# A change to a kernel

A Trainium2 kernel in Tile. Each change is traced through the code before it is run; then its result is given, and at the end why.

## The inputs

From the reference program:

~~~python
D_MODEL = 2048
BATCH = 1
SEQ = 256
DEPTH = 1
HEAD_DIM = 128
N_MEM = 256
GRID_W = 64
DIL_PAIRS = ((128, 1), (512, 4), (2048, 16))
A_HEADS_PER_GROUP = 2
A_HEADS = A_HEADS_PER_GROUP * len(DIL_PAIRS)
A_BLOCK = 64
B_Q_HEADS = 6
B_KV_HEADS = 2
B_QBLOCK = 128
ROPE_THETA = 10000.0
C_HEADS = 4
N_BRANCH = 3
REL_BUCKETS = 32
REL_MAX_DIST = 1024
D_FF = -(-8 * D_MODEL // (3 * 256)) * 256
EPS = 1e-6
NEG = -1e30
A_W = A_HEADS * HEAD_DIM
A_OUT_W = A_HEADS_PER_GROUP * HEAD_DIM
B_QW = B_Q_HEADS * HEAD_DIM
B_KVW = B_KV_HEADS * HEAD_DIM
C_W = C_HEADS * HEAD_DIM
IN_SPLITS = (A_W, A_W, A_W, B_QW, B_KVW, B_KVW, C_W, N_BRANCH * D_MODEL)
IN_W = sum(IN_SPLITS)
kernel_name = "hybrid_gated_dilated_gqa_mem_encoder"
_drawn_inputs = setup_inputs
def setup_inputs(seed: int = 0) -> dict:
    key = jax.random.key(seed)
    ks = jax.random.split(key, 24)
    f32 = jnp.float32
    def w(k, shape, fan_in):
        return jax.random.normal(k, shape, f32) * (fan_in ** -0.5)
    def gain(k, shape):
        return 1.0 + 0.05 * jax.random.normal(k, shape, f32)
    Dp = DEPTH
    return {
        "x": jax.random.normal(ks[0], (BATCH, SEQ, D_MODEL), f32),
        "mem": jax.random.normal(ks[1], (BATCH, N_MEM, D_MODEL), f32),
        "rel_bias": 0.5 * jax.random.normal(ks[2], (REL_BUCKETS, A_HEADS), f32),
        "g_mix": gain(ks[3], (Dp, D_MODEL)),
        "w_in": w(ks[4], (Dp, D_MODEL, IN_W), D_MODEL),
        "g_qa": gain(ks[5], (Dp, HEAD_DIM)),
        "g_ka": gain(ks[6], (Dp, HEAD_DIM)),
        "g_qb": gain(ks[7], (Dp, HEAD_DIM)),
        "g_kb": gain(ks[8], (Dp, HEAD_DIM)),
        "g_mem": gain(ks[9], (Dp, D_MODEL)),
        "w_mem_kv": w(ks[10], (Dp, D_MODEL, 2 * C_W), D_MODEL),
        "g_qc": gain(ks[11], (Dp, HEAD_DIM)),
        "g_kc": gain(ks[12], (Dp, HEAD_DIM)),
        "w_br_a": w(ks[13], (Dp, A_OUT_W, D_MODEL), A_OUT_W),
        "w_br_b": w(ks[14], (Dp, B_QW, D_MODEL), B_QW),
        "w_br_c": w(ks[15], (Dp, C_W, D_MODEL), C_W),
        "w_o": w(ks[16], (Dp, D_MODEL, D_MODEL), D_MODEL),
        "g_ffn": gain(ks[17], (Dp, D_MODEL)),
        "w_ffn_in": w(ks[18], (Dp, D_MODEL, 2 * D_FF), D_MODEL),
        "w_ffn_out": w(ks[19], (Dp, D_FF, D_MODEL), D_FF),
    }
def setup_inputs(seed=0):
    import zlib
    import numpy as np
    out = dict(_drawn_inputs(seed))
    spreads = {}
    factors = {'g_mix': 6.194,
     'g_qa': 8.0,
     'g_ka': 8.0,
     'g_qb': 8.0,
     'g_kb': 8.0,
     'g_mem': 8.0,
     'g_qc': 8.0,
     'g_kc': 8.0,
     'g_ffn': 8.0}
    for name, (base, spread) in spreads.items():
        noise = np.random.default_rng([zlib.crc32(name.encode()), seed]).standard_normal(out[name].shape)
        drawn = base * np.exp(spread * noise) if base else spread * noise
        out[name] = __import__('jax').numpy.asarray(drawn.astype(out[name].dtype))
    for name, factor in factors.items():
        out[name] = (out[name] * factor).astype(out[name].dtype)
    return out
~~~

## The kernel

This version passes the check below.

~~~python
import math
from contextlib import ExitStack
import numpy as np
import concourse.bass as bass
import concourse.tile as tile
from concourse import mybir
from concourse.masks import make_identity
from concourse._compat import with_exitstack
F32 = mybir.dt.float32
F32R = mybir.dt.float32r
I32 = mybir.dt.int32
AF = mybir.ActivationFunctionType
ALU = mybir.AluOpType
AX = mybir.AxisListType
P = 128
S = 256
T = S // P
D = 2048
KT = D // P
HD = 128
DFF = 5632
NC = 512
KF = DFF // P
PK = 2
AHEAD = 4
HEAD_GAINS = ("qa", "ka", "qb", "kb", "qc", "kc")
HEAD_LAG, SM_LAG, EVAC_LAG, PV_LAG = 5, 6, 3, 2
EPS = 1e-6
SCALE = 1.0 / math.sqrt(HD)
NEG = -1e30
A_HEADS, B_HEADS, B_KV, C_HEADS = 6, 6, 2, 4
DILS = ((64, 1), (64, 4), (64, 16))
BUCKETS, MAX_DIST = 32, 1024
GRID_W, THETA = 64, 10000.0
RELS = 2 * S - 1
_OFF = {"qa": 0, "ka": 6, "va": 12, "qb": 18, "kb": 24, "vb": 26, "qc": 28}
SLOTS = [(s[:2], int(s[2])) for s in """
    qc0 qc1 qc2 qc3  kb0 qb0 qb1 qb2  kb1 qb3 qb4 vb0  qb5 vb1 va0 va2
    ka0 ka2 ka4 qa0  qa2 qa4 ka1 ka3  ka5 qa1 qa3 qa5  va4 va1 va3 va5""".split()]
MEM_SLOTS = [("kc", _i) for _i in range(4)] + [("vc", _i) for _i in range(4)]
STEPS = "d0 D0 d4 D4 f1 d5 g1 D5 h1 f2 g2 d6 h2 f3 g3 h3 p0 p2 D6 q0 q2 d7 D7".split()
STEPS_GATE = "d0 D0 d4 D4 f1 d5 g1 D5 h1 f2 g2 d6 h2 f3 g3 h3 p0 p2 D6 q0 q2 d7 D7".split()
STEPS_FFN = "d0 D0 d1 D1 d4 D4 f2 d5 g2 D5 h2 f3 d6 g3 h3 p0 D6 q0 d7 D7".split()
STEPS_O = "d0 D0 d1 D1 f2 d4 g2 D4 h2 d5 f3 D5 g3 d6 h3 p0 D6 q0 d7 D7".split()
STEPS_OUT = "d0 D0 d1 D1 d2 D2 f6 d3 g6 D3 h6 f7 d4 g7 h7 p0 D4 q0 d5 D5".split()
STEPS_LAST = "d0 f2 D0 g2 d1 h2 f3 D1 g3 d4 h3 p0 D4 q0 d5 D5".split()
STEPS_OUT2 = "d0 f5 D0 g5 d1 h5 f6 D1 g6 d2 h6 f7 D2 g7 d3 h7 p0 p2 D3 q0 q2 d4 D4".split()
class InOrder:
    class _Engine:
        def __init__(self, owner, engine):
            self.owner, self.engine = owner, engine
        def __getattr__(self, name):
            op = getattr(self.engine, name)
            def issue(*args, **kw):
                ins = op(*args, **kw)
                if self.owner.on:
                    self.owner.tc.keep_in_program_order(ins)
                return ins
            return issue
    def __init__(self, tc):
        self.tc, self.on, self.before = tc, False, {}
        for name in ("tensor", "sync"):
            setattr(self, name, self._Engine(self, getattr(tc.nc, name)))
        for name in ("vector", "scalar", "gpsimd"):
            setattr(self, name, getattr(tc.nc, name))
    def follow(self, ins):
        if self.on:
            last = self.before.get(ins.ins.engine)
            if last is not None:
                self.tc.add_manual_dep(ins.ins, last, mybir.DependencyInfo(mybir.DependencyClass.NoSync,
                                                                           mybir.DependencyReason.DATA),
                                       reason="follow")
            self.before[ins.ins.engine] = ins.ins.name
@with_exitstack
def encoder_block(ctx: ExitStack, tc: tile.TileContext, a: dict, out: bass.AP):
    nc = InOrder(tc)
    const = ctx.enter_context(tc.tile_pool(name="const", bufs=1))
    small = ctx.enter_context(tc.tile_pool(name="small", bufs=4))
    wp = ctx.enter_context(tc.tile_pool(name="wp", bufs=4))
    rp = ctx.enter_context(tc.tile_pool(name="rp", bufs=6, side="right"))
    big = ctx.enter_context(tc.tile_pool(name="big", bufs=11, side="right"))
    mid = ctx.enter_context(tc.tile_pool(name="mid", bufs=5, side="right"))
    dram = ctx.enter_context(tc.tile_pool(name="dram", bufs=1, space=bass.MemoryType.DRAM))
    heads = ExitStack()
    early = heads.enter_context(tc.tile_pool(name="early", bufs=1))
    small.tile([P, 16], F32, name="fill", bufs=1)
    psum = ctx.enter_context(tc.tile_pool(name="psum", bufs=4, space=bass.MemoryType.PSUM))
    def s8(shape, name, dt=F32R, pool=None):
        return (pool or big).tile(shape, dt, name=name, tag="s8")
    def s4(shape, name, dt=F32):
        return mid.tile(shape, dt, name=name, tag="s4")
    def bank(name, tag="at"):
        return psum.tile([P, NC], F32, name=name, tag=tag)
    def split(hi, lo, src, scale=None):
        if scale is None:
            nc.scalar.activation(hi, src, AF.Copy)
            nc.vector.tensor_sub(lo, src, hi.bitcast(F32))
        else:
            nc.scalar.activation(hi, src, AF.Copy, scale=scale)
            nc.vector.scalar_tensor_tensor(lo, src, scale, hi.bitcast(F32), op0=ALU.mult, op1=ALU.subtract)
    def rsqrt(v, shape):
        y = small.tile(shape, F32, name="rs_y")
        h = small.tile(shape, I32, name="rs_h")
        nc.vector.tensor_scalar(h, v.bitcast(I32), 1, None, op0=ALU.logical_shift_right)
        nc.vector.tensor_scalar(y.bitcast(I32), h, -1.0, float(0x5F3759DF), op0=ALU.mult, op1=ALU.add)
        for _ in range(3):
            t = small.tile(shape, F32, name="rs_t")
            y2 = small.tile(shape, F32, name="rs_y")
            nc.vector.scalar_tensor_tensor(t, y, -0.5, y, op0=ALU.mult, op1=ALU.mult)
            nc.vector.tensor_mul(t, t, v)
            nc.vector.scalar_tensor_tensor(y2, t, 1.5, y, op0=ALU.add, op1=ALU.mult)
            y = y2
        return y
    def row_scale(ss, r):
        v = small.tile([P, T], F32, name="rs_v")
        nc.vector.tensor_scalar(v, ss, 1.0 / D, EPS, op0=ALU.mult, op1=ALU.add)
        y = rsqrt(v, [P, T])
        nc.vector.tensor_copy(r[:, 0], y)
        nc.vector.tensor_mul(r[:, 1], y, y)
    side, now = [], [0]
    def advance(job):
        try:
            lag = next(job[1])
            job[0] = now[0] + (lag or 1)
            return lag is not None
        except StopIteration:
            side.remove(job)
            return True
    def start(steps):
        job = [0, steps]
        side.append(job)
        advance(job)
    def tick():
        now[0] += 1
        for job in list(side):
            if job[0] <= now[0] and advance(job):
                break
    def urgent(steps):
        while True:
            with tc.high_priority():
                try:
                    lag = next(steps)
                except StopIteration:
                    return
            yield lag
    def finish():
        while side:
            tick()
    loads, spare = [0], []
    def load(src, k0, nk, parts=1):
        loads[0] += 1
        raw = (spare[0] if spare and loads[0] % 4 == 0 else rp).tile([P, PK, NC], F32, name="raw")
        c = k0 % PK * NC
        for k in range(0, nk, nk // parts):
            n = nk // parts
            nc.sync.dma_start(out=raw[:, k:k + n].rearrange("p k n -> p (k n)"),
                              in_=src[k0 // PK][:, c + k * NC:c + (k + n) * NC])
        return raw
    def product(src, lhs, nk, head=(), beside={}):
        ps = [bank("mm", "mm") for _ in range(T)]
        k0 = 0
        while k0 < nk:
            n = head[0] if head else min(PK, nk - k0)
            head = head[1:]
            if k0 in beside:
                start(beside[k0])
            lhs(k0)
            raw = load(src, k0, n)
            hi = wp.tile([P, PK, NC], F32R, name="whi", bufs=4)
            lo = wp.tile([P, PK, NC], F32R, name="wlo", bufs=4)
            split(hi[:, :n], lo[:, :n], raw[:, :n])
            for i in range(n):
                k = k0 + i
                xh, xl = lhs(k)
                for t in range(T):
                    c = slice(t * P, (t + 1) * P)
                    nc.tensor.matmul(ps[t], lhsT=xh[:, c], rhs=hi[:, i], start=(k == 0), stop=False)
                    nc.tensor.matmul(ps[t], lhsT=xh[:, c], rhs=lo[:, i], start=False, stop=False)
                    nc.tensor.matmul(ps[t], lhsT=xl[:, c], rhs=hi[:, i], start=False, stop=(k == nk - 1))
                tick()
            k0 += n
        return ps
    def load_T(src, g, tag):
        tiles = [s8([P, 4, 2, S], tag) for _ in range(KT // 4)]
        raws, have = {}, set()
        def get(k, fetch=False):
            k0 = k // 2 * 2
            tl = tiles[k // 4]
            if k0 not in raws:
                raws[k0] = early.tile([P, 2, S], F32, name="rawT", bufs=4)
                nc.sync.dma_start(out=raws[k0], in_=src[k0 // 2].rearrange("p (k s) -> p k s", s=S))
            if not fetch and k0 not in have:
                have.add(k0)
                for i in range(k0, k0 + 2):
                    split(tl[:, i % 4, 0], tl[:, i % 4, 1], raws[k0][:, i - k0], g[:, i:i + 1])
            return tl[:, k % 4, 0], tl[:, k % 4, 1]
        return get
    known = set()
    def row_sums(src, r, pace, name):
        ss = small.tile([P, T, 2], F32, name="rss", bufs=1)
        for t in range(T):
            for h in range(2):
                rows = s4([P, D // 2], "rows")
                nc.sync.dma_start(out=rows, in_=src[t * P:(t + 1) * P, h * (D // 2):(h + 1) * (D // 2)])
                yield pace
                nc.scalar.activation(rows, rows, AF.Square, accum_out=ss[:, t, h:h + 1])
        sr = small.tile([P, T], F32, name="ss", bufs=1)
        nc.vector.tensor_reduce(sr, ss, axis=AX.X, op=ALU.add)
        row_scale(sr, r)
        known.add(name)
    def transposed(src, dst, g=None, lag=1, also=None):
        for h in range(2):
            if h:
                yield lag
            tp = bank("tp", "mm" if h and nc.on else "at")
            for k in range(2):
                for t in range(T):
                    nc.tensor.transpose(tp[:, k * S + t * P:k * S + (t + 1) * P],
                                        src[t][:, (2 * h + k) * P:(2 * h + k + 1) * P], ident)
            if g is None:
                d = dst(2 * h, 2)
                split(d[0], d[1], tp.rearrange("p (k s) -> p k s", s=S))
                if also:
                    full = s4([P, 4, P], "ffull")
                    nc.scalar.activation(full, tp.rearrange("p (b s) -> p b s", s=P), AF.Copy)
                    also(h, full)
            else:
                for k in range(2):
                    d = dst(2 * h + k, 1)
                    split(d[0], d[1], tp[:, k * S:(k + 1) * S], g(2 * h + k))
    gT = const.tile([P, 3, KT], F32, name="gT")
    nc.scalar.dma_start(out=gT, in_=a["g_rows"])
    ident = const.tile([P, P], F32, name="ident")
    make_identity(tc.nc, ident)
    idle = bank("idle", "mm")
    for _ in range(11):
        nc.tensor.matmul(idle[:, :P], lhsT=ident, rhs=ident, start=True, stop=True)
    two = const.tile([P, 2], F32, name="two")
    nc.vector.memset(two[:, :1], 1.0)
    nc.scalar.activation(two[:, 1:], two[:, :1], AF.Copy)
    gh = early.tile([P, 6, HD], F32, name="gh")
    rope = early.tile([P, 2, T, HD // 2], F32, name="rope")
    turns = early.tile([P, 2, 2, T, HD], F32, name="turns")
    relb = const.tile([P, A_HEADS], F32, name="relb")
    def constants():
        v = a["g_heads"]
        nc.sync.dma_start(out=gh, in_=bass.AP(tensor=v.tensor, offset=v.offset, ap=[[0, P], [HD, 6], [1, HD]]))
        yield 1
        nc.sync.dma_start(out=rope, in_=a["rope"])
        nc.vector.memset(relb[:64], NEG)
        nc.sync.dma_start(out=relb[:BUCKETS], in_=a["rel_bias"])
        yield 4
        for i, name in enumerate(("qb", "kb")):
            g = gh[:, HEAD_GAINS.index(name)].rearrange("p (d c) -> p d c", c=2)
            for c in range(2):
                to = [turns[:, i, w].rearrange("p t (d c) -> p t d c", c=2)[:, :, :, c] for w in range(2)]
                of = [g[:, :, k].unsqueeze(1).broadcast_to([P, T, HD // 2]) for k in (c, 1 - c)]
                nc.vector.tensor_mul(to[0], rope[:, 0], of[0])
                nc.vector.scalar_tensor_tensor(to[1], rope[:, 1], 2.0 * c - 1.0, of[1], op0=ALU.mult, op1=ALU.mult)
    def hold(n, steps):
        yield n
        yield from steps
    def fetch(get, pace):
        for k in range(0, KT, 2):
            get(k)
            yield pace
    bias = []
    def biases():
        tiles = [s8([P, 3, T, S], f"bias{i}", F32) for i in range(2)]
        bias.extend(tiles)
        yield 4
        for g in range(3):
            oneh, ones = s4([P, NC], "oneh"), s4([P, NC], "ones", F32R)
            nc.sync.dma_start(out=oneh[:64], in_=a["onehot"][:, g])
            yield 3
            nc.scalar.activation(ones[:64], oneh[:64], AF.Copy)
            rep = small.tile([P, P], F32, name="rep", bufs=1)
            reps = small.tile([P, 2, P], F32R, name="reps", bufs=1)
            for i in range(2):
                nc.vector.tensor_copy(rep[:64, 64 * i:64 * i + 64],
                                      relb[:64, 2 * g + i:2 * g + i + 1].to_broadcast([64, 64]))
            ps = bank("bias_ps")
            split(reps[:64, 0], reps[:64, 1], rep[:64])
            for i in range(2):
                nc.tensor.matmul(ps, lhsT=reps[:64, i], rhs=ones[:64], start=(i == 0), stop=(i == 1))
            row = s4([P, RELS], "row")
            nc.scalar.activation(row, ps[:, :RELS], AF.Copy)
            flat = dram.tile([P, RELS], F32, name=f"flat{g}")
            nc.sync.dma_start(out=flat, in_=row)
            yield 2
            for i in range(2):
                for h in range(2):
                    nc.sync.dma_start(out=tiles[i][64 * h:64 * h + 64, g],
                                      in_=bass.AP(tensor=flat.tensor,
                                                  offset=flat.offset + 64 * i * RELS + S - 1 - P * (T - 1) - 64 * h,
                                                  ap=[[RELS - 1, 64], [P, T], [1, S]]))
            yield 1
    count, more = [0], []
    def halves(*srcs):
        count[0] += 1
        pool, n = (more[0], 1) if more and count[0] % 5 == 0 else (wp, 4)
        hi = pool.tile([P, PK, NC], F32R, name="whi", bufs=n)
        lo = pool.tile([P, PK, NC], F32R, name="wlo", bufs=n)
        n = 0
        for v in srcs:
            v = v.unsqueeze(1) if len(v.shape) == 2 else v
            o = slice(n, n + v.shape[1])
            nc.follow(nc.scalar.activation(hi[:, o], v, AF.Copy))
            due.append((lo[:, o], v, hi[:, o].bitcast(F32)))
            n += v.shape[1]
        return hi, lo
    due = []
    def low(n):
        while len(due) > n:
            nc.follow(nc.vector.tensor_sub(*due.pop(0)))
    def pair(src, lhs, order, done, forms=None, operand=None, parts=None):
        those = [int(o[1:]) for o in order if o[0] == "f"]
        seven = len(those)
        left = {"X": 3 * seven}
        for o in order:
            for b in {"f": "Y", "g": "WZ", "h": "V", "d": "YV" * 2, "D": "ZQ" * 2}.get(o[0], ""):
                left[b] = left.get(b, 0) + 1
        ps, tl = {}, {}
        if seven:
            t2 = s8([P, seven, NC], "t2", F32)
            t3 = s8([P, seven, NC], "t3", F32)
        def mul(b, st, hi, lo):
            first = b not in ps
            if first:
                ps[b] = bank("mm" + b, "at" if b in "XYZ" else "mm")
            left[b] -= 1
            chain = b == "X"
            stop = left[b] == 0 or chain and left[b] % seven == 0
            nc.tensor.matmul(ps[b], lhsT=st[0], rhs=hi, start=first, stop=False, skip_group_check=chain)
            nc.tensor.matmul(ps[b], lhsT=st[0], rhs=lo, start=False, stop=False, skip_group_check=chain)
            nc.tensor.matmul(ps[b], lhsT=st[1], rhs=hi, start=False, stop=stop, skip_group_check=chain)
        def at(k, t):
            h, l = lhs(k)
            return h[:, t * P:(t + 1) * P], l[:, t * P:(t + 1) * P]
        def copy(to, b):
            with tc.high_priority():
                nc.scalar.activation(tl[to[0]][:, to[1]], ps[b], AF.Copy)
        def sums(c):
            if not seven or parts:
                return [ps[b] for b in ("YV", "ZQ")[c]]
            to = tl["AB"[c]]
            for t in range(T):
                nc.vector.tensor_add(to[:, t], ps[("YV", "ZQ")[c][t]], to[:, t])
            return to
        def whole(u, c):
            def ready():
                if operand and c == 0:
                    operand(2 * u, True)
                parts = 2 if operand and u + c == 0 else 1
                raw = load((src(u, c),), 0, PK, parts)
                if operand and c == 0:
                    operand(2 * u)
                elif operand and 2 * u + 2 < KT:
                    operand(2 * u + 2, True)
                hi, lo = halves(*(raw[:, k] for k in range(PK)) if parts == 2 else (raw,))
                def products():
                    for t in range(T):
                        for k in range(2):
                            mul(("YV", "ZQ")[c][t], at(2 * u + k, t), hi[:, k], lo[:, k])
                return products
            return ready
        held, begun = {}, set()
        def fetch_both(u):
            b2, b1 = (load((src(u, c),), 0, PK) for c in (1, 0))
            nc.gpsimd.dma_start(out=b2[:, 0], in_=src(u, 0)[:, :NC], accum_op=ALU.add)
            held[u] = b1, b2
        def first(u):
            def ready():
                b1, b2 = held[u]
                hi, lo = halves(b1)
                def products():
                    mul("X", at(2 * u, 0), hi[:, 0], lo[:, 0])
                    mul("Y", at(2 * u + 1, 0), hi[:, 1], lo[:, 1])
                    if left["X"] == 2 * seven:
                        tl["A"], tl["B"] = s4([P, 2, NC], "SA"), s4([P, 2, NC], "SB")
                        copy(("A", 0), "X")
                return products
            return ready
        def second(u):
            def ready():
                b1, b2 = held[u]
                s2, s3 = t2[:, those.index(u)], t3[:, those.index(u)]
                nc.follow(nc.vector.tensor_add(s2, b2[:, 0], b2[:, 1]))
                nc.follow(nc.vector.tensor_sub(s3, s2, b1[:, 0]))
                hi, lo = halves(b2)
                def products():
                    mul("W", forms(u, 0), hi[:, 0], lo[:, 0])
                    mul("Z", forms(u, 2), hi[:, 1], lo[:, 1])
                    if left["W"] == 0:
                        copy(("B", 1), "W")
                return products
            return ready
        def third(u):
            def ready():
                b1 = held.pop(u)[0]
                nc.follow(nc.vector.tensor_add(b1[:, 1], t2[:, those.index(u)], b1[:, 1]))
                hi, lo = halves(b1[:, 1])
                return lambda: mul("V", at(2 * u + 1, 1), hi[:, 0], lo[:, 0])
            return ready
        def rest(o, v):
            tt, f = (t2, 1) if o == "p" else (t3, 3)
            n = min(2, seven - v)
            def ready():
                hi, lo = halves(tt[:, v:v + n])
                def products():
                    for i in range(n):
                        mul("X", forms(those[v + i], f), hi[:, i], lo[:, i])
                    if v + n == seven:
                        if o == "p":
                            copy(("B", 0), "X")
                            nc.vector.tensor_sub(tl["B"][:, 0], tl["B"][:, 1], tl["B"][:, 0])
                        else:
                            copy(("A", 1), "X")
                            nc.vector.tensor_sub(tl["B"][:, 1], tl["B"][:, 1], tl["A"][:, 1])
                            for c in range(2 if parts else 0):
                                for t in range(T):
                                    parts(c, t, tl["AB"[c]][:, t])
                return products
            return ready
        kinds = {"d": lambda u: whole(u, 0), "D": lambda u: whole(u, 1), "f": first, "g": second, "h": third,
                 "p": lambda v: rest("p", v), "q": lambda v: rest("q", v)}
        steps = [kinds[o[0]](int(o[1:])) for o in order]
        for i, ready in enumerate(steps):
            for o in order[i:i + AHEAD + 1]:
                if o[0] == "f" and int(o[1:]) in those and int(o[1:]) not in begun:
                    begun.add(int(o[1:]))
                    fetch_both(int(o[1:]))
            products = ready()
            if i + 2 < len(steps):
                yield products
                continue
            def ending(products=products, c=i + 2 - len(steps)):
                products()
                with tc.high_priority():
                    done(c, sums(c))
            yield ending
    def run(pairs, ahead):
        nc.on = True
        waiting = []
        for p in pairs:
            for products in p:
                low(1)
                waiting.append(products)
                if len(waiting) > ahead:
                    waiting.pop(0)()
                    tick()
        low(0)
        for products in waiting:
            products()
            tick()
        nc.on = False
    whole_k = lambda n: [d + str(u) for u in range(n) for d in "dD"]
    block_pair = lambda w, n: lambda u, c: w[n + c][u]
    headT, V = {}, {}
    s2 = heads.enter_context(tc.tile_pool(name="s2", bufs=16))
    def take_slots(ps, slots, r, name="x"):
        n = sum(s[0][0] != "v" for s in slots)
        if n:
            y = s4([P, T, 4, HD], "y")
            sq = s4([P, T, 4, HD], "sq")
            ss = small.tile([P, T, 4], F32, name="hss")
            for t in range(T):
                src = ps[t][:, :n * HD].rearrange("p (n d) -> p n d", d=HD)
                nc.scalar.activation(sq[:, t, :n], src, AF.Square)
            nc.vector.tensor_reduce(ss[:, :, :n], sq[:, :, :n], axis=AX.X, op=ALU.add)
            yield EVAC_LAG
        while name not in known:
            yield None
        if n:
            v = small.tile([P, T, 4], F32, name="hv")
            f = small.tile([P, T, 4], F32, name="hf")
            each = lambda w: r[:, w].unsqueeze(2).broadcast_to([P, T, n])
            nc.vector.tensor_mul(ss[:, :, :n], ss[:, :, :n], each(1))
            nc.vector.tensor_scalar(v[:, :, :n], ss[:, :, :n], 1.0 / HD, EPS, op0=ALU.mult, op1=ALU.add)
            nc.vector.tensor_mul(f[:, :, :n], rsqrt(v[:, :, :n], [P, T, n]), each(0))
            yield EVAC_LAG
            for t in range(T):
                for j in range(n):
                    nc.scalar.activation(y[:, t, j], ps[t][:, j * HD:(j + 1) * HD], AF.Copy, scale=f[:, t, j:j + 1])
            turned = slots[0][0][1] == "b"
            rot = s4([P, T, 4, HD], "rot") if turned else None
            j = 0
            while j < n:
                m = 1
                while j + m < n and slots[j + m][0] == slots[j][0]:
                    m += 1
                if turned:
                    tab = turns[:, ("qb", "kb").index(slots[j][0])]
                    for t in range(T):
                        cs, sn = (tab[:, w, t].unsqueeze(1).broadcast_to([P, m, HD]) for w in range(2))
                        yt, other = y[:, t, j:j + m], sq[:, t, j:j + m]
                        nc.vector.tensor_mul(rot[:, t, j:j + m], yt, cs)
                        pairs = lambda v: v.rearrange("p n (d c) -> p n d c", c=2)
                        for c in range(2):
                            nc.vector.tensor_mul(pairs(other)[:, :, :, c], pairs(yt)[:, :, :, 1 - c],
                                                 pairs(sn)[:, :, :, c])
                        nc.vector.tensor_add(rot[:, t, j:j + m], rot[:, t, j:j + m], other)
                else:
                    g = gh[:, HEAD_GAINS.index(slots[j][0])]
                    nc.gpsimd.tensor_mul(y[:, :, j:j + m], y[:, :, j:j + m],
                                         g.unsqueeze(1).unsqueeze(1).broadcast_to([P, T, m, HD]))
                j += m
            y = rot if turned else y
        for i in range(n, len(slots)):
            v = s2.tile([P, 2, T, HD], F32R, name="V", tag="s2")
            V[slots[i]] = v
            for t in range(T):
                split(v[:, 0, t], v[:, 1, t], ps[t][:, i * HD:(i + 1) * HD], r[:, 0, t:t + 1])
        if n:
            yield HEAD_LAG
            for j in range(n):
                tp = bank("hT")
                for t in range(T):
                    nc.tensor.transpose(tp[:, t * P:(t + 1) * P], y[:, t, j], ident)
                hT = s2.tile([P, 2, S], F32R, name="headT", tag="s2")
                with tc.high_priority():
                    split(hT[:, 0], hT[:, 1], tp[:, :S])
                headT[slots[j]] = hT
                if j % 2 and j < n - 1:
                    yield 1
        yield 2
        run_jobs()
    def attend(qs, ks, vs, bias, kt):
        g = len(qs)
        pr = s8([P, T, 3, S], "pr", F32)
        mx = small.tile([P, T], F32, name="mx")
        row = [T - 1 - t if bias is not None else t for t in range(T)]
        for i in range(g):
            sc = bank("sc")
            q, k = headT[qs[i]], headT[ks[i]]
            for t in range(T):
                c = slice(t * P, (t + 1) * P)
                o = sc[:, row[t] * S:(row[t] + 1) * S]
                nc.tensor.matmul(o, lhsT=q[:, 0, c], rhs=k[:, 0], start=True, stop=False)
                nc.tensor.matmul(o, lhsT=q[:, 0, c], rhs=k[:, 1], start=False, stop=False)
                nc.tensor.matmul(o, lhsT=q[:, 1, c], rhs=k[:, 0], start=False, stop=True)
            scv = sc.rearrange("p (t s) -> p t s", s=S)
            if bias is not None:
                nc.vector.scalar_tensor_tensor(pr[:, :, i, :], scv, SCALE, bias[:, i], op0=ALU.mult, op1=ALU.add)
                yield 1
        srcs, scale = (scv, SCALE) if bias is None else (pr.rearrange("p t g s -> p t (g s)"), 1.0)
        nc.vector.tensor_reduce(mx, srcs, axis=AX.X, op=ALU.max)
        nm = small.tile([P, T], F32, name="nm")
        nc.vector.tensor_scalar(nm, mx, -scale, None, op0=ALU.mult)
        den = small.tile([P, T], F32, name="den")
        dst = pr[:, :, :g, :].rearrange("p t g s -> p t (g s)")
        for t in range(T):
            nc.scalar.activation(dst[:, t], srcs[:, t], AF.Exp, bias=nm[:, t:t + 1], scale=scale,
                                 accum_out=den[:, t:t + 1])
        inv = small.tile([P, T], F32, name="inv")
        nc.vector.reciprocal(inv, den)
        for t in range(T):
            nc.vector.tensor_scalar(dst[:, t], dst[:, t], inv[:, t:t + 1], None, op0=ALU.mult)
        yield SM_LAG
        while not all(v in V for v in vs):
            yield None
        pTs = []
        def turn(i):
            tp = bank("pT")
            for k in range(T):
                for t in range(T):
                    nc.tensor.transpose(tp[:, k * S + t * P:k * S + (t + 1) * P],
                                        pr[:, row[t], i, k * P:(k + 1) * P], ident)
            pT = s4([P, 2, T, S], "pT", F32R)
            with tc.high_priority():
                split(pT[:, 0], pT[:, 1], tp.rearrange("p (k s) -> p k s", s=S))
            pTs.append(pT)
        turn(0)
        ops = bank("o")
        for i in range(g):
            yield PV_LAG
            if i + 1 < g:
                turn(i + 1)
            v, pT = V[vs[i]], pTs[i]
            for k in range(T):
                nc.tensor.matmul(ops[:, :S], lhsT=v[:, 0, k], rhs=pT[:, 0, k], start=(i + k == 0), stop=False)
                nc.tensor.matmul(ops[:, :S], lhsT=v[:, 0, k], rhs=pT[:, 1, k], start=False, stop=False)
                nc.tensor.matmul(ops[:, :S], lhsT=v[:, 1, k], rhs=pT[:, 0, k], start=False,
                                 stop=(i == g - 1 and k == T - 1))
        o = oT[kt // 4]
        split(o[:, kt % 4, 0], o[:, kt % 4, 1], ops[:, :S])
    jobs = [([("qc", h)], [("kc", h)], [("vc", h)], 2 + h) for h in range(C_HEADS)]
    jobs += [([("qb", h)], [("kb", h // 3)], [("vb", h // 3)], 6 + h) for h in range(B_HEADS)]
    jobs += [(*[[(n, i + 2 * g) for g in range(3)] for n in ("qa", "ka", "va")], i) for i in range(2)]
    def run_jobs():
        while jobs and all(s in headT for s in jobs[0][0] + jobs[0][1]):
            q, k, v, kt = jobs.pop(0)
            start(attend(q, k, v, bias[kt] if kt < 2 else None, kt))
    scales = const.tile([P, 3, 2, T], F32, name="scales")
    r_m, r_x, r_f = (scales[:, i] for i in range(3))
    memT = load_T(a["memT"], gT[:, 1], "memT")
    xT = load_T(a["xT"], gT[:, 0], "xT")
    def beginning():
        start(hold(6, row_sums(a["mem"], r_m, 3, "mem")))
        start(hold(10, constants()))
        start(hold(5, fetch(xT, 2)))
        yield pair(block_pair(a["w_mem"], 0), memT, whole_k(KT // 2),
                   lambda c, r: start(take_slots(r, MEM_SLOTS[4 * c:4 * c + 4], r_m, "mem")), operand=memT)
    run(beginning(), 3)
    oT = [s8([P, 4, 2, S], f"oT{i}") for i in range(3)]
    ol = lambda k: (oT[k // 4][:, k % 4, 0], oT[k // 4][:, k % 4, 1])
    for c in range(8):
        sums = {} if c else {0: row_sums(a["x"], r_x, 4, "x")}
        start(take_slots(product(a["w_qkv"][c], xT, KT, beside=sums), SLOTS[4 * c:4 * c + 4], r_x))
        if c == 0:
            start(biases())
    mg = [s8([P, D], f"mg{t}", F32) for t in range(T)]
    for j in range(2):
        n0 = j * NC
        gp = product(a["w_gate"][j], xT, KT)
        sg = s4([P, T, NC], "sg")
        for t in range(T):
            nc.scalar.activation(sg[:, t], gp[t], AF.Sigmoid, scale=r_x[:, 0, t:t + 1])
        bp = product(a["w_br"][j][:1], ol, 2)
        for t in range(T):
            nc.vector.tensor_mul(mg[t][:, n0:n0 + NC], bp[t], sg[:, t])
    finish()
    heads.close()
    more.append(ctx.enter_context(tc.tile_pool(name="more", bufs=1)))
    spare.append(ctx.enter_context(tc.tile_pool(name="spare", bufs=2)))
    tail = ctx.enter_context(tc.tile_pool(name="tail", bufs=4))
    mT, x1T, x = [], [], []
    ss1 = const.tile([P, T, 4], F32, name="ss1")
    def token_sums(full, to):
        raw = s4([P, 4, P], "fraw")
        nc.vector.tensor_sub(raw[:, :2], full[:, :2], full[:, 1::2])
        nc.vector.tensor_sub(raw[:, 2], raw[:, 1], full[:, 0])
        nc.vector.tensor_add(raw[:, 3], raw[:, 2], full[:, 2])
        split(to[:, 0], to[:, 1], raw)
    def sums_of(lhs, these, room):
        def steps():
            for u, to in zip(these, room):
                full = s4([P, 4, P], "ffull")
                for k in range(2):
                    nc.vector.tensor_add(full[:, 2 * k:2 * k + 2].rearrange("p t s -> p (t s)"),
                                         *(v.bitcast(F32) for v in lhs(2 * u + k)))
                token_sums(full, to)
                yield 1
        start(steps())
        return by_pair(these, room)
    def by_pair(these, room):
        return lambda u, f: (room[these.index(u)][:, 0, (f + 1) % 4], room[these.index(u)][:, 1, (f + 1) % 4])
    def form_room(n, pool=None):
        tiles = [s8([P, 2, 2, 4, P], "forms", pool=pool) for _ in range((n + 1) // 2)]
        return [tiles[i // 2][:, i % 2] for i in range(2 * len(tiles))]
    def merging():
        forms = sums_of(xT, (1, 2, 3), form_room(3, tail))
        for b, (g0, k0, k1) in enumerate(((0, 0, 2), (8, 2, 6), (4, 6, 12))):
            for j in (0, 2) if b else (2,):
                sg = [None, None]
                def gates(c, r, sg=sg):
                    sg[c] = r
                    for t in range(T):
                        nc.scalar.activation(r[:, t], r[:, t], AF.Sigmoid, scale=r_x[:, 0, t:t + 1])
                def merge(c, r, j=j, b=b, sg=sg):
                    n0 = (j + c) * NC
                    for t in range(T):
                        nc.vector.tensor_mul(sg[c][:, t] if b else mg[t][:, n0:n0 + NC], r[t], sg[c][:, t])
                    def later():
                        yield 1
                        for t in range(T):
                            m = mg[t][:, n0:n0 + NC]
                            nc.vector.tensor_add(m, m, sg[c][:, t])
                        if b == 2:
                            to = s8([P, 2, 4, S], "mT", pool=tail)
                            mT.append(to)
                            yield 2
                            yield from transposed([mg[t][:, n0:n0 + NC] for t in range(T)],
                                                  lambda k, n: (to[:, 0, k:k + n], to[:, 1, k:k + n]))
                    if b:
                        start(urgent(later()))
                yield pair(block_pair(a["w_gate"], g0 + j), xT, STEPS if b else STEPS_GATE, gates, forms)
                yield pair(lambda u, c, j=j, k0=k0: a["w_br"][j + c][k0 // PK + u], lambda k, k0=k0: ol(k0 + k),
                           whole_k((k1 - k0) // 2), merge)
    x1l = lambda k: (x1T[k // 4][:, 0, k % 4], x1T[k // 4][:, 1, k % 4])
    forms, room = [], []
    def projecting():
        x.extend(s8([P, D], f"x{t}", F32) for t in range(T))
        for t in range(T):
            nc.sync.dma_start(out=x[t], in_=a["x"][t * P:(t + 1) * P, :])
        x1T.extend(s8([P, 2, 4, S], "x1T") for _ in range(4))
        mTl = lambda k: (mT[k // 4][:, 0, k % 4], mT[k // 4][:, 1, k % 4])
        oforms = sums_of(mTl, (2, 3), form_room(2))
        for n in (0, 2):
            def add(c, r, n=n):
                xc = [x[t][:, (n + c) * NC:(n + c + 1) * NC] for t in range(T)]
                for t in range(T):
                    nc.vector.tensor_add(xc[t], r[:, t], xc[t])
                def later():
                    yield 1
                    sq = s4([P, T, NC], "sq")
                    for t in range(T):
                        nc.scalar.activation(sq[:, t], xc[t], AF.Square, accum_out=ss1[:, t, n + c:n + c + 1])
                    yield 2
                    yield from transposed(xc, lambda k, m: (x1T[n + c][:, 0, k], x1T[n + c][:, 1, k]),
                                          lambda k: gT[:, 2, 4 * (n + c) + k:4 * (n + c) + k + 1], 2)
                    if n + c == 1:
                        room.extend(form_room(3))
                        forms.append(sums_of(x1l, (1, 2, 3), room[:3]))
                    elif n + c == 3:
                        yield 2
                        ssr = small.tile([P, T], F32, name="ss", bufs=1)
                        nc.vector.tensor_reduce(ssr, ss1, axis=AX.X, op=ALU.add)
                        row_scale(ssr, r_f)
                start(urgent(later()))
            yield pair(block_pair(a["w_o"], n), mTl, STEPS_O, add, oforms)
    def store(t, o):
        nc.sync.dma_start(out=out[t * P:(t + 1) * P, o], in_=x[t][:, o])
        yield 1
    def feeding():
        for c0, c1 in ((0, 4), (4, 8), (8, KF // 4)):
            hT = []
            last = c1 == KF // 4
            hTl = lambda k, hT=hT: (hT[k // 4][:, 0, k % 4], hT[k // 4][:, 1, k % 4])
            late = form_room(2)
            for n in range(c0, c1):
                halves_of = []
                def hidden(c, v, av=halves_of, late=late if n == c1 - 1 - last else []):
                    if c == 0:
                        av.append(v)
                        for t in range(T):
                            nc.scalar.activation(v[:, t], v[:, t], AF.Silu, scale=r_f[:, 0, t:t + 1])
                        return
                    av, bv = av[0], v
                    tl = s8([P, 2, 4, S], "hT", pool=tail)
                    hT.append(tl)
                    def later():
                        yield 1
                        nc.vector.tensor_mul(av, av, bv)
                        yield 3
                        yield from transposed([av[:, t] for t in range(T)],
                                              lambda k, m: (tl[:, 0, k:k + m], tl[:, 1, k:k + m]), lag=2,
                                              also=late and (lambda h, v: token_sums(v, late[h])))
                    start(urgent(later()))
                yield pair(lambda u, c, n=n: a["w_ffn"][n][2 * u + c], x1l, STEPS if n else STEPS_FFN, hidden,
                           lambda u, f: forms[0](u, f))
            if last:
                pairs = STEPS_LAST, STEPS_LAST
                out_forms = by_pair((2, 3), late)
            else:
                pairs = STEPS_OUT, STEPS_OUT2
                sums_of(hTl, (5,), room[3:])
                out_forms = by_pair((5, 6, 7), room[3:] + late)
            for n in (0, 2):
                def output(c, r, n=n, last=last):
                    for t in range(T):
                        rt = r[t] if last else r[:, t]
                        for h in range(2 if last and n + c == 3 else 1):
                            w = NC if not (last and n + c == 3) else NC // 2
                            o = slice((n + c) * NC + h * w, (n + c) * NC + (h + 1) * w)
                            nc.vector.scalar_tensor_tensor(x[t][:, o], rt[:, h * w:(h + 1) * w],
                                                           r_f[:, 0, t:t + 1], x[t][:, o],
                                                           op0=ALU.mult, op1=ALU.add)
                            if last:
                                start(hold(1 if n else 4, store(t, o)))
                def parts(c, t, v, n=n):
                    xc = x[t][:, (n + c) * NC:(n + c + 1) * NC]
                    nc.vector.scalar_tensor_tensor(xc, v, r_f[:, 0, t:t + 1], xc, op0=ALU.mult, op1=ALU.add)
                yield pair(lambda u, c, n=n, c0=c0: a["w_ffn_out"][n + c][2 * c0 + u], hTl, pairs[n // 2], output,
                           out_forms, parts=parts if last else None)
    def everything():
        for stage in (merging, projecting, feeding):
            yield from stage()
    run(everything(), 4)
    finish()
def _bucket(rel):
    nb = BUCKETS // 2
    n = abs(rel)
    me = nb // 2
    if n < me:
        b = n
    else:
        b = min(nb - 1, me + int(math.log(n / me) / math.log(MAX_DIST / me) * (nb - me)))
    return b + (nb if rel > 0 else 0)
def _onehot():
    m = np.zeros((64, 3, NC), np.float32)
    for g, (radius, dil) in enumerate(DILS):
        for i in range(RELS):
            rel = i - (S - 1)
            ok = rel % dil == 0 and abs(rel // dil) <= radius
            m[_bucket(rel) if ok else BUCKETS, g, i] = 1.0
    return m
def _rope():
    rows = S // GRID_W
    r = np.repeat(np.arange(rows), GRID_W).astype(np.float32)
    c = np.tile(np.arange(GRID_W), rows).astype(np.float32)
    nf = HD // 4
    inv = (np.float64(THETA) ** (-np.arange(nf, dtype=np.float32) / np.float32(nf)).astype(np.float64)).astype(np.float32)
    ang = np.concatenate([r[:, None] * inv, c[:, None] * inv], -1).astype(np.float64)
    t = np.stack([np.cos(ang), np.sin(ang)]).astype(np.float32)
    return t.reshape(2, T, P, HD // 2).transpose(2, 0, 1, 3)
def _blocks(w):
    k, n = w.shape
    return w.reshape(k // P // PK, PK, P, n // NC, NC).transpose(3, 0, 2, 1, 4).reshape(n // NC, -1, P, PK * NC)
def _pairs(v, w):
    return np.stack([v, w], 2).reshape(v.shape[0], -1, *v.shape[2:])
def _layout(i):
    w_in = i["w_in"][0]
    cols = np.concatenate([np.arange(P) + P * (_OFF[n] + j) for n, j in SLOTS])
    by_k = lambda v: v[0].reshape(KT, P).T
    toks = lambda v: v[0].T.reshape(KT // 2, 2, P, S).transpose(0, 2, 1, 3).reshape(KT // 2, P, 2 * S)
    f = i["w_ffn_in"][0]
    d = {
        "x": i["x"][0], "mem": i["mem"][0], "xT": toks(i["x"]), "memT": toks(i["mem"]),
        "g_rows": np.stack([by_k(i[n]) for n in ("g_mix", "g_mem", "g_ffn")], 1),
        "g_heads": np.concatenate([i["g_" + n] for n in HEAD_GAINS]),
        "rel_bias": i["rel_bias"],
        "w_qkv": _blocks(w_in[:, cols]), "w_gate": _blocks(w_in[:, 32 * P:]),
        "w_mem": _blocks(i["w_mem_kv"][0]),
        "w_br": _blocks(np.concatenate([i["w_br_a"][0], i["w_br_c"][0], i["w_br_b"][0]])),
        "w_o": _blocks(i["w_o"][0]),
        "w_ffn": _pairs(_blocks(f[:, :DFF]), _blocks(f[:, DFF:])),
        "w_ffn_out": _blocks(i["w_ffn_out"][0]),
        "onehot": _onehot(), "rope": _rope(),
    }
    return d
def kernel(**inputs):
    import concourse.bacc as _bacc
    from concourse.bass_utils import run_bass_kernel_spmd as _run
    inputs = {n: np.asarray(v) for n, v in inputs.items()}
    nc = _bacc.Bacc("TRN2", target_bir_lowering=False, num_devices=1, dynamic_dma_scratch_size=4096)
    arrays, aps = {}, {}
    for name, v in _layout(inputs).items():
        v = np.ascontiguousarray(v)
        arrays[f"in_{name}"] = v
        aps[name] = nc.dram_tensor(f"in_{name}", v.shape, mybir.dt.from_np(v.dtype), kind="ExternalInput").ap()
    out = nc.dram_tensor("out_0", (S, D), F32, kind="ExternalOutput").ap()
    with tile.TileContext(nc, schedule_with_timeline_sim=True) as tc:
        encoder_block(tc, aps, out)
    r = _run(nc, [arrays], core_ids=[0])
    return r.results[0]["out_0"].reshape(1, S, D)
~~~

## The check

Each version is built for the chip and then run in the instruction-level simulator with its race detector on. The run must end, and the outputs must be finite and agree with the reference within bounds. A version can fail by a data race, a semaphore race, a deadlock, NaN or inf, wrong values, a read of memory that it has not written, or a refusal by the build. The simulator fills memory that was never written with NaN and refuses most reads of bytes that still belong to an earlier tile. Tile gives a tile its slot at its first write; tiles of one tag take their slots in the order in which the code first writes them, while other ready work may be reordered; a deadlock over slots is found when the kernel is built.

## Change 1, to the kernel above

~~~diff
--- before.py
+++ after.py
@@ -38,13 +38,14 @@
     qc0 qc1 qc2 qc3  kb0 qb0 qb1 qb2  kb1 qb3 qb4 vb0  qb5 vb1 va0 va2
     ka0 ka2 ka4 qa0  qa2 qa4 ka1 ka3  ka5 qa1 qa3 qa5  va4 va1 va3 va5""".split()]
 MEM_SLOTS = [("kc", _i) for _i in range(4)] + [("vc", _i) for _i in range(4)]
-STEPS = "d0 D0 d4 D4 f1 d5 g1 D5 h1 f2 g2 d6 h2 f3 g3 h3 p0 p2 D6 q0 q2 d7 D7".split()
+STEPS = "d0 D0 d4 f1 D4 g1 d5 h1 f2 D5 g2 d6 h2 f3 g3 h3 p0 p2 D6 q0 q2 d7 D7".split()
 STEPS_GATE = "d0 D0 d4 D4 f1 d5 g1 D5 h1 f2 g2 d6 h2 f3 g3 h3 p0 p2 D6 q0 q2 d7 D7".split()
+STEPS_IN = "d0 D0 d5 f1 D5 g1 h1 f2 d6 g2 h2 f3 g3 h3 f4 g4 h4 p0 p2 D6 q0 q2 d7 D7".split()
 STEPS_FFN = "d0 D0 d1 D1 d4 D4 f2 d5 g2 D5 h2 f3 d6 g3 h3 p0 D6 q0 d7 D7".split()
 STEPS_O = "d0 D0 d1 D1 f2 d4 g2 D4 h2 d5 f3 D5 g3 d6 h3 p0 D6 q0 d7 D7".split()
 STEPS_OUT = "d0 D0 d1 D1 d2 D2 f6 d3 g6 D3 h6 f7 d4 g7 h7 p0 D4 q0 d5 D5".split()
-STEPS_LAST = "d0 f2 D0 g2 d1 h2 f3 D1 g3 d4 h3 p0 D4 q0 d5 D5".split()
-STEPS_OUT2 = "d0 f5 D0 g5 d1 h5 f6 D1 g6 d2 h6 f7 D2 g7 d3 h7 p0 p2 D3 q0 q2 d4 D4".split()
+STEPS_LAST = "d0 D0 d1 D1 f2 d4 g2 h2 f3 g3 h3 p0 D4 q0 d5 D5".split()
+STEPS_OUT2 = "d0 D0 d1 f5 D1 g5 d2 h5 f6 D2 g6 d3 h6 f7 g7 h7 p0 p2 D3 q0 q2 d4 D4".split()
 class InOrder:
     class _Engine:
         def __init__(self, owner, engine):
@@ -149,7 +150,7 @@
     loads, spare = [0], []
     def load(src, k0, nk, parts=1):
         loads[0] += 1
-        raw = (spare[0] if spare and loads[0] % 4 == 0 else rp).tile([P, PK, NC], F32, name="raw")
+        raw = (spare[0] if spare and loads[0] % 7 == 0 else rp).tile([P, PK, NC], F32, name="raw")
         c = k0 % PK * NC
         for k in range(0, nk, nk // parts):
             n = nk // parts
@@ -622,7 +623,7 @@
     finish()
     heads.close()
     more.append(ctx.enter_context(tc.tile_pool(name="more", bufs=1)))
-    spare.append(ctx.enter_context(tc.tile_pool(name="spare", bufs=2)))
+    spare.append(ctx.enter_context(tc.tile_pool(name="spare", bufs=1)))
     tail = ctx.enter_context(tc.tile_pool(name="tail", bufs=4))
     mT, x1T, x = [], [], []
     ss1 = const.tile([P, T, 4], F32, name="ss1")
@@ -700,8 +701,11 @@
                     yield from transposed(xc, lambda k, m: (x1T[n + c][:, 0, k], x1T[n + c][:, 1, k]),
                                           lambda k: gT[:, 2, 4 * (n + c) + k:4 * (n + c) + k + 1], 2)
                     if n + c == 1:
-                        room.extend(form_room(3))
-                        forms.append(sums_of(x1l, (1, 2, 3), room[:3]))
+                        room.extend(form_room(4) + [spare[0].tile([P, 2, 4, P], F32R, name="form")])
+                        forms.append(by_pair((1, 2, 3, 4), room[:4]))
+                        sums_of(x1l, (1, 2, 3), room[:3])
+                    elif n + c == 2:
+                        sums_of(x1l, (4,), room[3:4])
                     elif n + c == 3:
                         yield 2
                         ssr = small.tile([P, T], F32, name="ss", bufs=1)
@@ -737,15 +741,15 @@
                                               lambda k, m: (tl[:, 0, k:k + m], tl[:, 1, k:k + m]), lag=2,
                                               also=late and (lambda h, v: token_sums(v, late[h])))
                     start(urgent(later()))
-                yield pair(lambda u, c, n=n: a["w_ffn"][n][2 * u + c], x1l, STEPS if n else STEPS_FFN, hidden,
+                yield pair(lambda u, c, n=n: a["w_ffn"][n][2 * u + c], x1l, STEPS_IN if n else STEPS_FFN, hidden,
                            lambda u, f: forms[0](u, f))
             if last:
                 pairs = STEPS_LAST, STEPS_LAST
                 out_forms = by_pair((2, 3), late)
             else:
                 pairs = STEPS_OUT, STEPS_OUT2
-                sums_of(hTl, (5,), room[3:])
-                out_forms = by_pair((5, 6, 7), room[3:] + late)
+                sums_of(hTl, (5,), room[4:])
+                out_forms = by_pair((5, 6, 7), room[4:] + late)
             for n in (0, 2):
                 def output(c, r, n=n, last=last):
                     for t in range(T):
@@ -823,7 +827,7 @@
     import concourse.bacc as _bacc
     from concourse.bass_utils import run_bass_kernel_spmd as _run
     inputs = {n: np.asarray(v) for n, v in inputs.items()}
-    nc = _bacc.Bacc("TRN2", target_bir_lowering=False, num_devices=1, dynamic_dma_scratch_size=4096)
+    nc = _bacc.Bacc("TRN2", target_bir_lowering=False, num_devices=1, dynamic_dma_scratch_size=8192)
     arrays, aps = {}, {}
     for name, v in _layout(inputs).items():
         v = np.ascontiguousarray(v)
~~~

### Trace

1. The hunks in order:
- STEPS is reordered, STEPS_IN is added (f1 to f4), and STEPS_LAST and STEPS_OUT2 are reordered.
- `load` takes `spare` when `loads[0] % 7 == 0` instead of 4.
- Pool `spare` goes from `bufs=2` to 1.
- `room` becomes `form_room(4)` plus one tile "form" from `spare`. The forms for pair 4 are made at `n + c == 2`.
- Feeding uses STEPS_IN for `n` above 0, and `room[3:]` becomes `room[4:]`.
- The DMA scratch goes from 4096 to 8192.

2. Do the new schedules cover all of K? STEPS_IN has whole pairs 0, 5, 6, 7 and split pairs 1 to 4, so eight pairs. `seven` is 4 and `left["X"]` is 12. After f4 it is 8, so tiles A and B are created and X is copied. p0 and p2 take it to 4 and q0 and q2 to 0. `t2` is 4*512*4 = 8192 bytes, the size of an s8 slot. STEPS has whole pairs 0, 4 to 7 and split 1 to 3. STEPS_OUT2 has whole 0 to 4 and split 5 to 7. STEPS_LAST has whole 0, 1, 4, 5 and split 2, 3. All f steps precede p, and p precedes q. Closed.

3. Are the forms written before being read? `form_room(4)` gives two s8 tiles, four entries, and `room[4]` is [P, 2, 4, P], the same shape as an entry. Pairs 1 to 3 read `x1l(2..7)`, that is x1T[0] and x1T[1], complete at `n + c == 1`. Pair 4 reads `x1l(8)` and `x1l(9)`, in x1T[2], which `transposed` fills just before the `n + c == 2` branch. STEPS_FFN reads only entries for 2 and 3, and pair 4 is first read in n = 1. `room[4:]` is one entry, indexed for pair 5 ahead of `late`. Closed.

4. Space, in bytes per partition with 32-byte padding:
- const 864; small 3072; wp 32768; rp 24576; big 11*8192 = 90112; mid 20480.
- heads: early 16384 plus s2 32768 = 49152. Later: more 8192, spare 4096 + 4096, tail 32768, again 49152.
- The sum is 221024.

Taking the scratch as bytes per partition, the limit is at most 229376 - 8192 = 221184. That leaves at most 160 bytes. It fits on these figures, although narrowly.

5. `spare` now has one slot for tag "raw". Load m, when m is a multiple of 7, must be released before load m+7 can be written. A split pair keeps b2 from `fetch_both` until its g step and b1 until its h step. Can a load seven later be needed before that? Other loads draw on rp, which has six slots.

6. Positions of loads inside one STEPS_IN pair, with `AHEAD` 4 (window of five steps):
- i=0: the window reaches f1 at index 3, so #1 is f1's b2 and #2 its b1; then d0 is #3.
- i=1: D0 is #4. i=2: d5 is #5.
- i=3: the window reaches f2 at index 7, #6 and #7.
- i=4: D5 is #8.
- i=5: g1 reads b2 (#1).
- i=7: f3 is #9, #10. i=8: d6 is #11. i=10: f4 is #12, #13. Then D6, d7, D7 are #14 to #16.

So #1 and #8 collide on `spare` if #1 is a multiple of 7. #8 is consumed at i=4, and #1 is consumed at i=5.

7. Is the order between those two consumers forced? In `halves`, `nc.follow(nc.scalar.activation(hi[:, o], v, AF.Copy))` adds an edge from each activation to the last one on that engine while `nc.on` is set, and `run` sets it. The activation of D5 is emitted at i=4, that of g1 at i=5, so g1's activation follows D5's. The slot of #1 needs g1's activation of b2, its `tensor_add` and its `tensor_sub` before release. Thus if #1 is in `spare`, D5's DMA waits for g1, g1's activation waits for D5's activation, and that waits for D5's DMA. The question is whether the phase ever occurs.

8. Count `loads[0]`. Memory pair `whole_k(8)`: 16. Eight products of 8: 64, total 80. Two gate products of 8 and two branch products of 1: 18, total 98, which is 0 mod 7.
- Merging: five split pairs of 16 = 80. The `w_br` pairs take 2, 4, 4, 6, 6 = 22. Total 200.
- Projecting: 2*16, total 232.
- Feeding, first chunk: n=0 to 3, 4*16, total 296. Output pairs 2*16, total 328.

9. Test each pair on the way, with N loads before it:
- Merging STEPS_GATE starts at N=98: spare positions 7 and 14. The hazards there are 1 and 2.
- STEPS pairs start at 116, 136, 156, 178, residues 4, 3, 2, 3: spare positions 3, 4, 5, 4 and seven later. In STEPS the hazards are 1 (D4 is #8, before g1) and 2 (d5 is #9, before h1). None met.
- STEPS_O starts at 200 and 216, residues 4 and 6: positions 3 and 1. Hazard is 2: #9 blocks D4's load behind it on the ordered sync queue. Position 1 is f2's b2, whose successor #8 is f3's b2, not needed by g2. None met.
- STEPS_FFN starts at 232, residue 1: position 6; hazards 3 and 4. None met.
- STEPS_IN starts at 248, 264, 280, residues 3, 5, 0; the hazard needs residue 6. Not met.
- STEPS_OUT starts at 296, residue 2, position 5; hazards 3 and 4. STEPS_OUT2 starts at 312, residue 4, position 3; hazards 1 and 2. Not met.

10. Second chunk, n=4. The call is `STEPS_IN if n else STEPS_FFN`, so STEPS_IN, with N=328, residue 6. Load #329 = 47*7 is position 1, f1's b2, and goes to `spare`. Load #336 = 48*7 is position 8, D5, and goes to the same single slot. The cycle of step 7 is closed. The "form" tile has its own tag and gives no second "raw" slot. Timing cannot help, since the follow edge and the slot dependency are fixed in the program.

11. Could the earlier layout have absorbed the same shape? With `bufs=2` and every fourth load, the tile between two such loads is an ordinary one freed early, so a second slot was available from the free pool. With one slot nothing remains. The accumulating DMA into b2 still reaches `b2[:, 0]` after its own load by tracked dependency, so no race arises there.

12. Weighing: coverage, forms and space close, space by at most 160 bytes. The fault at n=4 is certain on every schedule: D5's raw tile waits for f1's b2, whose reader is ordered behind D5's reader. The forecast is a deadlock over slots, found when the kernel is built.

Verdict before the run: it deadlocks (chance of passing: 6 in 100).

### Result

The version deadlocked.

~~~text
DeadlockException: Deadlock detected!
Tile raw_8542 (needed by I-8543, InstDMACopy from kernel.py::56) is waiting for a slot of tag 'raw' (without tag= or offset=, a tile's tag is its name) of pool 'spare' (bufs=1); all of that tag's slots are held by raw_8467.
If the tiles on a line above must be live at the same time, raise bufs= for their tag or give some of them another tag.
  line 837, in kernel: with tile.TileContext(nc, schedule_with_timeline_sim=True) as tc:
~~~

## Trying a fix

Step 10 found it, with step 7's cycle: `raw_8467`, load 329, is f1's b2, and `raw_8542`, load 336, is D5's, both in `spare` (`bufs=1`). Tiles from `fetch_both` outlive later loads, so they must stay in `rp`.

~~~diff
--- before.py
+++ after.py
@@ -149,7 +149,7 @@
             tick()
     loads, spare = [0], []
-    def load(src, k0, nk, parts=1):
+    def load(src, k0, nk, parts=1, kept=False):
         loads[0] += 1
-        raw = (spare[0] if spare and loads[0] % 7 == 0 else rp).tile([P, PK, NC], F32, name="raw")
+        raw = (spare[0] if spare and not kept and loads[0] % 7 == 0 else rp).tile([P, PK, NC], F32, name="raw")
         c = k0 % PK * NC
         for k in range(0, nk, nk // parts):
@@ -368,5 +368,5 @@
         held, begun = {}, set()
         def fetch_both(u):
-            b2, b1 = (load((src(u, c),), 0, PK) for c in (1, 0))
+            b2, b1 = (load((src(u, c),), 0, PK, kept=True) for c in (1, 0))
             nc.gpsimd.dma_start(out=b2[:, 0], in_=src(u, 0)[:, :NC], accum_op=ALU.add)
             held[u] = b1, b2
~~~

Only `whole` loads reach `spare`, and each is read with no later load needed first. `rp` takes more: in every schedule at most two split pairs and one whole tile are live, five of six slots. No byte is added, so step 4's sum stays. The risk left is a fault over another tag, such as `s4`, that the first deadlock hid. Chance of passing: 84 in 100.

The patched version passed the check.

The check bears out the patch, though no run counted how many slots stay held; the patched version was not run on a chip. It cures the fault for the check and adds no order edge, giving up `spare` for split-pair tiles.

"must stay in `rp`" is too strong: two spare slots held such tiles before. "at most two split pairs" is false: when f4 is fetched, f2's b1, f3's two and f4's two are live, and so is f2's b2, whose subtraction `low(1)` has not yet issued. That makes six, all the slots of `rp`, not five.

## Why change 1 failed

A one-slot pool is safe only if the last reader of the tile in it is not ordered behind a reader of the next tile sent there. The rule comes from `load` and from the edges of `nc.follow`. `if o[0] == "f" and int(o[1:]) in those and int(o[1:]) not in begun:` fetches a split pair up to four steps early, and so creates such holders. In the original kernel, two spare slots used every fourth load allowed one to stay held.

On a chip. The build stops while the instructions are being ordered, so no program exists and nothing reaches a chip.

The trace in hindsight. Step 10 decided it, with the follow edge from step 7. The load counts of step 8, the residues of step 9 and the byte sum of step 4 recount correctly.

Step 11 is false: "the tile between two such loads is an ordinary one freed early". At the STEPS pair starting at 116, in the original order, the every-fourth loads are positions 4, 8, 12 and 16. Position 8 is f2's b1, held until h2, and position 12 is f3's b1, fetched before h2. What protected it was that two slots sufficed for the two held tiles.

The patched version keeps the single spare slot, the 8192 scratch, "form" and the new step orders, so the fit in memory and the form coverage are settled for the check, though its pass does not confirm the figure of 160 bytes.

To carry over. When a counter sends every nth load to a one-slot pool and some loads are prefetched and held across steps, number the loads of each step list with its starting residue, and check that load m's last reader is not ordered behind load m+n's reader, nor behind the reader of a load that an in-order queue holds behind load m+n.
